# Feed-forward layers: a third seven-product unit in the later layers, weight sums partly by accumulating DMA, and a reworked step order and evacuation

A Trainium2 kernel in Tile, reviewed for correctness before it was run.

## The reference

~~~python
import jax
import jax.numpy as jnp
from jax import lax
import numpy as np
D_MODEL = 1024
BATCH = 1
SEQ = 256
DEPTH = 2
N_EVEN = (DEPTH + 1) // 2
N_ODD = DEPTH // 2
D_FF = 2816
RMS_EPS = 1e-6
MIX_WIDTH = D_MODEL
GMLP_WIDTH = MIX_WIDTH // 2
GMLP_GROUPS = 4
GMLP_GROUP_DIM = GMLP_WIDTH // GMLP_GROUPS
GMLP_CHUNK = 128
MOBA_WIDTH = MIX_WIDTH - GMLP_WIDTH
MOBA_HEAD_DIM = 128
MOBA_HEADS = MOBA_WIDTH // MOBA_HEAD_DIM
MOBA_BLOCK = 256
MOBA_TOPK = 3
MOBA_Q_CHUNK = 64
ROPE_THETA = 500000.0
ROT_DIM = MOBA_HEAD_DIM // 4
HYB_IN_WIDTH = 2 * GMLP_WIDTH + 3 * MOBA_WIDTH
CONV_WIDTH = 3
CONV_DIM = D_MODEL
NEG_INF = -1e30
kernel_name = 'hybrid_gmlp_moba_shortconv_macaron'
def rms_norm(x, g):
    xf = x.astype(jnp.float32)
    y = xf * lax.rsqrt(jnp.mean(xf * xf, axis=-1, keepdims=True) + RMS_EPS)
    return (y * g.astype(jnp.float32)).astype(x.dtype)
def swiglu(x, w_gate, w_up, w_down):
    return (jax.nn.silu(x @ w_gate) * (x @ w_up)) @ w_down
def partial_rotary(x, positions):
    half = ROT_DIM // 2
    inv_freq = ROPE_THETA ** (-jnp.arange(half, dtype=jnp.float32) / half)
    ang = positions.astype(jnp.float32)[..., None] * inv_freq
    cos = jnp.cos(ang)[:, :, None, :]
    sin = jnp.sin(ang)[:, :, None, :]
    xf = x.astype(jnp.float32)
    x1, x2, rest = xf[..., :half], xf[..., half:ROT_DIM], xf[..., ROT_DIM:]
    out = jnp.concatenate([x1 * cos - x2 * sin, x2 * cos + x1 * sin, rest], axis=-1)
    return out.astype(x.dtype)
def chunked_gmlp(u, v, v_norm, w_s, b_s):
    bsz, seq, _ = u.shape
    v = rms_norm(v, v_norm)
    v = v.reshape(bsz, seq // GMLP_CHUNK, GMLP_CHUNK, GMLP_GROUPS, GMLP_GROUP_DIM)
    causal = jnp.tril(jnp.ones((GMLP_CHUNK, GMLP_CHUNK), dtype=bool))
    w = jnp.where(causal, w_s, 0)
    mixed = jnp.einsum('gts,bnsgc->bntgc', w, v) + b_s.T[:, :, None]
    return u * mixed.reshape(bsz, seq, GMLP_WIDTH)
def moba_attention(q, k, v):
    bsz, seq, nh, hd = q.shape
    seq_p = -(-seq // MOBA_BLOCK) * MOBA_BLOCK
    pad = ((0, 0), (0, seq_p - seq), (0, 0), (0, 0))
    q, k, v = [jnp.pad(t, pad).transpose(0, 2, 1, 3) for t in (q, k, v)]
    nb = seq_p // MOBA_BLOCK
    k_blk = k.reshape(bsz, nh, nb, MOBA_BLOCK, hd)
    v_blk = v.reshape(bsz, nh, nb, MOBA_BLOCK, hd)
    k_mean = jnp.mean(k_blk.astype(jnp.float32), axis=3)
    n_sel = min(MOBA_TOPK, nb - 1)
    scale = hd ** -0.5
    nq = seq_p // MOBA_Q_CHUNK
    q_chunks = q.reshape(bsz, nh, nq, MOBA_Q_CHUNK, hd).transpose(2, 0, 1, 3, 4)
    gather_blocks = jax.vmap(jax.vmap(lambda blk, ix: blk[ix]))
    def one_chunk(args):
        qc, ci = args
        q0 = ci * MOBA_Q_CHUNK
        qblk = q0 // MOBA_BLOCK
        qpos = q0 + jnp.arange(MOBA_Q_CHUNK)
        qf = qc.astype(jnp.float32)
        k_own = lax.dynamic_index_in_dim(k_blk, qblk, axis=2, keepdims=False).astype(jnp.float32)
        v_own = lax.dynamic_index_in_dim(v_blk, qblk, axis=2, keepdims=False).astype(jnp.float32)
        kpos = qblk * MOBA_BLOCK + jnp.arange(MOBA_BLOCK)
        s_own = jnp.einsum('bhqd,bhkd->bhqk', qf, k_own) * scale
        s_own = jnp.where(kpos[None, :] <= qpos[:, None], s_own, NEG_INF)
        if n_sel > 0:
            gate = jnp.einsum('bhqd,bhnd->bhqn', qf, k_mean)
            gate = jnp.where(jnp.arange(nb) < qblk, gate, NEG_INF)
            _, sel = lax.top_k(gate, n_sel)
            valid = sel < qblk
            k_sel = gather_blocks(k_blk, sel).astype(jnp.float32)
            v_sel = gather_blocks(v_blk, sel).astype(jnp.float32)
            s_sel = jnp.einsum('bhqd,bhqnkd->bhqnk', qf, k_sel) * scale
            s_sel = jnp.where(valid[..., None], s_sel, NEG_INF)
            s_sel = s_sel.reshape(bsz, nh, MOBA_Q_CHUNK, n_sel * MOBA_BLOCK)
            p = jax.nn.softmax(jnp.concatenate([s_sel, s_own], axis=-1), axis=-1)
            p_sel = p[..., :n_sel * MOBA_BLOCK].reshape(bsz, nh, MOBA_Q_CHUNK, n_sel, MOBA_BLOCK)
            p_own = p[..., n_sel * MOBA_BLOCK:]
            out = (jnp.einsum('bhqnk,bhqnkd->bhqd', p_sel, v_sel)
                   + jnp.einsum('bhqk,bhkd->bhqd', p_own, v_own))
        else:
            p_own = jax.nn.softmax(s_own, axis=-1)
            out = jnp.einsum('bhqk,bhkd->bhqd', p_own, v_own)
        return out.astype(qc.dtype)
    out = lax.map(one_chunk, (q_chunks, jnp.arange(nq)))
    out = out.transpose(1, 0, 3, 2, 4).reshape(bsz, seq_p, nh, hd)[:, :seq]
    return out.reshape(bsz, seq, nh * hd)
def hybrid_ab_mixer(h, positions, w_in, v_norm, w_s, b_s, w_out):
    bsz, seq, _ = h.shape
    proj = h @ w_in
    cuts = [GMLP_WIDTH, 2 * GMLP_WIDTH, 2 * GMLP_WIDTH + MOBA_WIDTH, 2 * GMLP_WIDTH + 2 * MOBA_WIDTH]
    u, v_g, q, k, v = jnp.split(proj, cuts, axis=-1)
    a_out = chunked_gmlp(jax.nn.gelu(u), jax.nn.gelu(v_g), v_norm, w_s, b_s)
    heads = (bsz, seq, MOBA_HEADS, MOBA_HEAD_DIM)
    q = partial_rotary(q.reshape(heads), positions)
    k = partial_rotary(k.reshape(heads), positions)
    b_out = moba_attention(q, k, v.reshape(heads))
    return jnp.concatenate([a_out, b_out], axis=-1) @ w_out
def short_conv_mixer(h, w_in, conv_w, w_out):
    proj = h @ w_in
    b_gate, c_gate, xin = jnp.split(proj, 3, axis=-1)
    z = c_gate * xin
    y = lax.conv_general_dilated(z, conv_w[:, None, :], window_strides=(1,),
                                 padding=[(CONV_WIDTH - 1, 0)],
                                 dimension_numbers=('NWC', 'WIO', 'NWC'),
                                 feature_group_count=CONV_DIM)
    return (b_gate * y) @ w_out
def setup_inputs(seed: int = 0) -> dict:
    key = jax.random.key(seed)
    ks = jax.random.split(key, 16)
    def nrm(k, shape, fan_in):
        return jax.random.normal(k, shape, jnp.float32) * (fan_in ** -0.5)
    def gain(k, shape):
        return 1.0 + 0.02 * jax.random.normal(k, shape, jnp.float32)
    return {
        'x': jax.random.normal(ks[0], (BATCH, SEQ, D_MODEL), jnp.float32),
        'positions': jnp.broadcast_to(jnp.arange(SEQ, dtype=jnp.int32)[None, :], (BATCH, SEQ)),
        'ffn_norm': gain(ks[1], (DEPTH, 2, D_MODEL)),
        'ffn_w_gate': nrm(ks[2], (DEPTH, 2, D_MODEL, D_FF), D_MODEL),
        'ffn_w_up': nrm(ks[3], (DEPTH, 2, D_MODEL, D_FF), D_MODEL),
        'ffn_w_down': nrm(ks[4], (DEPTH, 2, D_FF, D_MODEL), D_FF),
        'mix_norm': gain(ks[5], (DEPTH, D_MODEL)),
        'hyb_w_in': nrm(ks[6], (N_EVEN, D_MODEL, HYB_IN_WIDTH), D_MODEL),
        'gmlp_v_norm': gain(ks[7], (N_EVEN, GMLP_WIDTH)),
        'gmlp_w_s': nrm(ks[8], (N_EVEN, GMLP_GROUPS, GMLP_CHUNK, GMLP_CHUNK), GMLP_CHUNK),
        'gmlp_b_s': 1.0 + 0.1 * jax.random.normal(ks[9], (N_EVEN, GMLP_GROUPS, GMLP_CHUNK), jnp.float32),
        'hyb_w_out': nrm(ks[10], (N_EVEN, MIX_WIDTH, D_MODEL), MIX_WIDTH),
        'conv_w_in': nrm(ks[11], (N_ODD, D_MODEL, 3 * CONV_DIM), D_MODEL),
        'conv_w': nrm(ks[12], (N_ODD, CONV_WIDTH, CONV_DIM), CONV_WIDTH),
        'conv_w_out': nrm(ks[13], (N_ODD, CONV_DIM, D_MODEL), CONV_DIM),
        'final_norm': gain(ks[14], (D_MODEL,)),
    }
def reference(x, positions, ffn_norm, ffn_w_gate, ffn_w_up, ffn_w_down, mix_norm,
              hyb_w_in, gmlp_v_norm, gmlp_w_s, gmlp_b_s, hyb_w_out,
              conv_w_in, conv_w, conv_w_out, final_norm):
    for layer in range(DEPTH):
        x = x + 0.5 * swiglu(rms_norm(x, ffn_norm[layer, 0]), ffn_w_gate[layer, 0],
                             ffn_w_up[layer, 0], ffn_w_down[layer, 0])
        h = rms_norm(x, mix_norm[layer])
        i = layer // 2
        if layer % 2 == 0:
            x = x + hybrid_ab_mixer(h, positions, hyb_w_in[i], gmlp_v_norm[i], gmlp_w_s[i],
                                    gmlp_b_s[i], hyb_w_out[i])
        else:
            x = x + short_conv_mixer(h, conv_w_in[i], conv_w[i], conv_w_out[i])
        x = x + 0.5 * swiglu(rms_norm(x, ffn_norm[layer, 1]), ffn_w_gate[layer, 1],
                             ffn_w_up[layer, 1], ffn_w_down[layer, 1])
    return rms_norm(x, final_norm)
_drawn_inputs = setup_inputs
def setup_inputs(seed=0):
    import zlib
    import numpy as np
    out = dict(_drawn_inputs(seed))
    spreads = {}
    factors = {'ffn_norm': 2.903, 'gmlp_v_norm': 24.603, 'final_norm': 8.257, 'gmlp_b_s': 3.157}
    for name, (base, spread) in spreads.items():
        noise = np.random.default_rng([zlib.crc32(name.encode()), seed]).standard_normal(out[name].shape)
        drawn = base * np.exp(spread * noise) if base else spread * noise
        out[name] = jnp.asarray(drawn.astype(out[name].dtype))
    for name, factor in factors.items():
        out[name] = (out[name] * factor).astype(out[name].dtype)
    return out
~~~

## The kernel before

This version passed the check below.

Parts that the change does not touch are left out, as marked.

~~~python
import math
from contextlib import ExitStack
import numpy as np
import concourse.bass as bass
import concourse.tile as tile
from concourse import mybir
from concourse._compat import with_exitstack
F32 = mybir.dt.float32
FR = mybir.dt.float32r
I32 = mybir.dt.int32
AF = mybir.ActivationFunctionType
ALU = mybir.AluOpType
AX = mybir.AxisListType
PSUM = bass.MemoryType.PSUM
P = 128
S = 256
NT = S // P
D = 1024
KB = D // P
FF = 2816
FB = FF // P
EPS = 1e-6
H = 4
HD = 128
HALF = 16
NEG = -1e30
RAW_BUFS = 5
HI_BUFS = 4
LO_BUFS = 4
AHEAD = 3
ORDERS = {"first": ((0, 1, 2, 4), (3,), "nnnsnnsnnsnnsnnsnnsnnsn"),
          "other": ((0, 2, 4), (1, 3), "nnsnsnsnssnsnsnsnsnssnsssn")}
class Item:
    def __init__(self, loads, split, sums=(), drop=None):
        self.loads, self.sums, self.split = loads, sums, split
        self.drop = [split] if drop is None else drop
class Weights:
    def __init__(self, nc, pool, items):
        self.nc, self.pool, self.items = nc, pool, items
        self.src = [load for item in items for load in item.loads]
        self.loaded = self.summed = self.highs = self.lows = self.used = 0
        self.raw, self.parts, self.queue = {}, {}, []
        self.free = [f"raw{i}" for i in range(RAW_BUFS)]
    def load_piece(self, i, s, e):
        name, src = self.src[i]
        if name not in self.raw:
            tag = self.free.pop(0)
            shape = [P, src[0].shape[1], sum(part.shape[2] for part in src)]
            self.raw[name] = self.pool.tile(shape, F32, tag=tag, bufs=1, name="raw"), tag
            self.loaded = i + 1
        at = 0
        for part in src:
            self.nc.sync.dma_start(self.raw[name][0][:, s:e, at:at + part.shape[2]], part[:, s:e])
            at += part.shape[2]
    def load(self):
        while self.loaded < len(self.src) and self.free:
            self.load_piece(self.loaded, 0, self.src[self.loaded][1][0].shape[1])
    def tile(self, i):
        return self.raw[self.items[i].split][0]
    def part(self, i, tag):
        parts = self.parts.setdefault(i, {})
        if tag not in parts:
            parts[tag] = self.pool.tile(list(self.tile(i).shape), FR, tag=tag,
                                        bufs=HI_BUFS if tag == "whi" else LO_BUFS, name=f"{tag}{i}")
        return parts[tag]
    def sums(self, n):
        while self.summed < min(len(self.items), n):
            for dst, x, y, op in self.items[self.summed].sums:
                self.nc.vector.tensor_tensor(self.raw[dst][0], self.raw[x][0], self.raw[y][0], op=op)
            self.summed += 1
    def high(self, i, s, e):
        self.nc.scalar.activation(self.part(i, "whi")[:, s:e], self.tile(i)[:, s:e], AF.Copy)
        self.highs = i + 1
    def low(self, i, s, e):
        hi, lo, raw = self.part(i, "whi"), self.part(i, "wlo"), self.tile(i)
        self.nc.vector.tensor_tensor(lo[:, s:e], raw[:, s:e], hi[:, s:e].bitcast(F32), op=ALU.subtract)
        self.lows = i + 1
        if e == raw.shape[1]:
            for name in self.items[i].drop:
                self.free.append(self.raw.pop(name)[1])
            self.load()
    def afterwards(self, fn):
        self.queue.append(fn)
    def catch_up(self):
        n = min(len(self.items), self.used + AHEAD)
        while self.highs < n:
            self.sums(self.highs + 1)
            self.high(self.highs, 0, self.tile(self.highs).shape[1])
        self.flush(min(len(self.items), self.used + AHEAD - 1))
        self.sums(self.used + AHEAD + 1)
    def flush(self, n=None):
        while self.lows < (self.highs if n is None else n):
            self.low(self.lows, 0, self.tile(self.lows).shape[1])
        queue, self.queue = self.queue, []
        for fn in queue:
            fn()
    def next(self, later=False):
        i = self.used
        self.used += 1
        if not later:
            self.catch_up()
        parts = self.parts.pop(i)
        return parts["whi"], parts["wlo"]
@with_exitstack
def block_kernel(ctx: ExitStack, tc: tile.TileContext, a, out):
    nc = tc.nc
    const = ctx.enter_context(tc.tile_pool(name="const", bufs=1))
    wpool = ctx.enter_context(tc.tile_pool(name="w", bufs=1))
    act = ctx.enter_context(tc.tile_pool(name="act", bufs=1))
    psum = ctx.enter_context(tc.tile_pool(name="psum", bufs=1, space=PSUM))
    ctx.enter_context(tc.manual_schedule())
    turns = {"ps": 0, "m": 0}
    def ps(i=None):
        if i is None:
            i = turns["ps"] = (turns["ps"] + 1) % 3
        return psum.tile([P, 2, 512], F32, tag=f"ps{i}", bufs=1, name="ps")
    def misc(i=None):
        if i is None:
            i = turns["m"] = (turns["m"] + 1) % 2
        return psum.tile([P, 512], F32, tag=f"m{i}", bufs=1, name="misc")
    def cols(w):
        return w.rearrange("(kb p) c -> p kb c", p=P)
    names = iter(range(1 << 20))
    def chunk(*src):
        name = next(names)
        return Item([(name, src)], name)
    def plain_unit(g, u, c):
        for k in range(0, KB, 4):
            for w in (g, u):
                yield chunk(w[:, k:k + 4, c])
    def sum_unit(g, u, c):
        b11, b12, b21, b22 = (next(names) for _ in range(4))
        lo, hi = slice(0, 4), slice(4, 8)
        yield Item([(b11, [u[:, lo, c]])], b11, drop=[])
        yield Item([(b12, [g[:, lo, c]])], b11, [(b11, b11, b12, ALU.subtract)], drop=[])
        yield Item([(b22, [g[:, hi, c]])], b11, [(b11, b11, b22, ALU.subtract)], drop=[])
        yield Item([], b22, drop=[])
        yield Item([], b12, [(b12, b12, b22, ALU.add)], drop=[b12, b22])
        yield Item([(b21, [u[:, hi, c]])], b21, drop=[])
        yield Item([], b11, [(b11, b11, b21, ALU.add)], drop=[b11, b21])
    def unit_cols(j):
        return slice(256 + j * 512, 256 + (j + 1) * 512)
    def ffn_items(l, s, natural):
        g, u, d = (cols(a[n][l, s]) for n in ("ffn_w_gate", "ffn_w_up", "ffn_w_down"))
        for k in range(0, KB, 4):
            yield chunk(g[:, k:k + 4, :256], u[:, k:k + 4, :256])
        plain, summed, order = ORDERS["other" if l or s else "first"]
        steps = {"n": (i for j in plain for i in plain_unit(g, u, unit_cols(j))),
                 "s": (i for j in summed for i in sum_unit(g, u, unit_cols(j)))}
        for c in order:
            yield next(steps[c])
        if natural:
            for c in range(2):
                for f in range(0, FB, 4):
                    yield chunk(d[:, f:min(f + 4, FB), c * 512:(c + 1) * 512])
        else:
            for dp in range(KB // 2):
                for f in range(0, FB, 8):
                    yield chunk(d[:, f:min(f + 8, FB), dp * 256:(dp + 1) * 256])
    def all_items():
        yield from ffn_items(0, 0, False)
        w = cols(a["hyb_w_in"][0])
        u = 0
        for c in (2, 3, 1, None, 4, None):
            if c is None:
                yield chunk(w[:, :, u * 256:(u + 1) * 256])
                u += 1
            else:
                for k in range(0, KB, 4):
                    yield chunk(w[:, k:k + 4, c * 512:(c + 1) * 512])
        w = cols(a["hyb_w_out"][0])
        for c in range(4):
            yield chunk(w[:, :, c * 256:(c + 1) * 256])
        yield from ffn_items(0, 1, False)
        yield from ffn_items(1, 0, False)
        w = cols(a["conv_w_in"][0])
        for c in range(4):
            for part in (1, 2, 0):
                yield chunk(w[:, :, part * 1024 + c * 256:part * 1024 + (c + 1) * 256])
        w = cols(a["conv_w_out"][0])
        for c in range(4):
            yield chunk(w[:, :, c * 256:(c + 1) * 256])
        yield from ffn_items(1, 1, True)
    W = Weights(nc, wpool, list(all_items()))
    ident = const.tile([P, P], F32, name="ident")
    nc.gpsimd.memset(ident, 0.0)
    nc.gpsimd.affine_select(out=ident, in_=ident, compare_op=ALU.not_equal, fill=1.0, base=0,
                            pattern=[[-1, P]], channel_multiplier=1)
    ones = const.tile([P, P], F32, name="ones")
    nc.vector.memset(ones, 1.0)
    causal = const.tile([P, NT * P], F32, name="causal")
    nc.gpsimd.memset(causal, 0.0)
    nc.gpsimd.affine_select(out=causal, in_=causal, compare_op=ALU.is_ge, fill=NEG, base=(NT - 1) * P,
                            pattern=[[-1, NT * P]], channel_multiplier=1)
    warm = const.tile([P, 1], F32, name="warm")
    gains = {}
    def gain_rows(dma, sources):
        rows = act.tile([P, P], F32, tag="rows", bufs=2, name="rows")
# ... lines 199 to 203 left out
        def columns():
            m = misc(1)
            nc.tensor.transpose(m[:, :P], rows, ident)
            g = const.tile([P, r0], F32, name=f"gains_{sources[0][0]}")
# ... lines 208 to 213 left out
    def gain(name, i):
        return gains[name][:, i:i + 1]
    def mm_t(dst, w, x, start, stop):
        whi, wlo = w
        nc.tensor.matmul(dst, whi, x, start=start, stop=False, skip_group_check=True)
        nc.tensor.matmul(dst[:, :S], wlo, x[:, :S], start=False, stop=stop, skip_group_check=True)
    def mm_run(dst, ws, xs, start, stop):
        n = len(xs)
        for k in range(0, n, 2):
            for i in (k, k + 1):
                nc.tensor.matmul(dst, ws[i][0], xs[i], start=start and i == 0, stop=False, skip_group_check=True)
            for i in (k, k + 1):
                nc.tensor.matmul(dst[:, :S], ws[i][1], xs[i][:, :S], start=False, stop=stop and i == n - 1,
                                 skip_group_check=True)
    def mm_s(dst, w, x, start, stop):
        whi, wlo = w
        nc.tensor.matmul(dst[:, :S], whi, x[:, :S], start=start, stop=False, skip_group_check=True)
        nc.tensor.matmul(dst[:, :S], whi, x[:, S:], start=False, stop=False, skip_group_check=True)
        nc.tensor.matmul(dst[:, :S], wlo, x[:, :S], start=False, stop=stop, skip_group_check=True)
    def mm_n(dst, x, w, start, stop):
        (whi, wlo), (xhi, xlo) = w, x
        nc.tensor.matmul(dst, xhi, whi, start=start, stop=False, skip_group_check=True)
        nc.tensor.matmul(dst, xhi, wlo, start=False, stop=False, skip_group_check=True)
        nc.tensor.matmul(dst, xlo, whi, start=False, stop=stop, skip_group_check=True)
    def rsqrt(dst, src, scale, bias=EPS):
        n = src.shape[-1]
        def tmp(name, dtype=F32):
            return act.tile([P, n], dtype, tag=f"rs_{name}{n}", bufs=1, name=f"rs_{name}")
        v, h, q, z = tmp("v"), tmp("h", I32), tmp("q"), tmp("z")
        nc.vector.tensor_scalar(v, src, scale, bias, op0=ALU.mult, op1=ALU.add)
        nc.vector.tensor_scalar(h, v.bitcast(I32), 1, None, op0=ALU.logical_shift_right)
        nc.vector.tensor_scalar(h, h, -1.0, float(0x5F1FFFF9), op0=ALU.mult, op1=ALU.add)
# ... lines 246 to 252 left out
        nc.vector.scalar_tensor_tensor(q, q, -10.0 / 3.0, q, op0=ALU.add, op1=ALU.mult)
        nc.vector.scalar_tensor_tensor(dst, q, 5.0, z, op0=ALU.add, op1=ALU.mult)
    def rsqrt_root(dst, src, scale, bias):
        v, q, y = (act.tile([P, 1], F32, tag=f"rr_{name}", bufs=1, name=f"rr_{name}") for name in "vqy")
        nc.scalar.activation(y, src, AF.Sqrt, scale=scale, bias=bias)
        nc.vector.tensor_scalar(v, src, scale, bias, op0=ALU.mult, op1=ALU.add)
        nc.vector.reciprocal(y, y)
        nc.vector.scalar_tensor_tensor(q, y, -0.5, y, op0=ALU.mult, op1=ALU.mult)
        nc.vector.tensor_tensor(q, q, v, op=ALU.mult)
        nc.vector.scalar_tensor_tensor(dst, q, 1.5, y, op0=ALU.add, op1=ALU.mult)
    def half(t, b):
        return t[:, b * S:(b + 1) * S]
    xT = [const.tile([P, 2 * S], F32, name=f"xT{c}") for c in range(KB // 2)]
    class Norm:
        def __init__(self, gain_of):
            self.gain_of = gain_of
            self.x = [None] * KB
            self.acc = act.tile([P, 2 * S], F32, tag="acc", bufs=1, name="acc")
            self.sums = self.rstd = self.rbc = None
        def parts(self, c, src):
            for b in range(2):
                d = 2 * c + b
                self.x[d] = act.tile([P, 2 * S], FR, tag=f"x{d}", name=f"x{d}")
                nc.scalar.activation(half(self.x[d], 0), half(src, b), AF.Copy, scale=self.gain_of(d))
            for b in range(2):
                d = 2 * c + b
                hi, lo = half(self.x[d], 0), half(self.x[d], 1)
                nc.vector.scalar_tensor_tensor(lo, half(src, b), self.gain_of(d), hi.bitcast(F32),
                                               op0=ALU.mult, op1=ALU.subtract)
        def squares(self, c):
            if c == 0:
                nc.scalar.activation(self.acc, xT[c], AF.Square)
            else:
                sq = act.tile([P, 2 * S], F32, tag="sq", bufs=2, name="sq")
                nc.scalar.activation(sq, xT[c], AF.Square)
                nc.vector.tensor_tensor(self.acc, self.acc, sq, op=ALU.add)
            if c == KB // 2 - 1:
                self.sums = act.tile([P, S], F32, tag="sums", bufs=1, name="sums")
                nc.vector.tensor_tensor(self.sums, half(self.acc, 0), half(self.acc, 1), op=ALU.add)
        def column(self):
            m = misc()
            for t in range(NT):
                nc.tensor.matmul(m[:, t:t + 1], self.sums[:, t * P:(t + 1) * P], ones[:, :1], start=True, stop=True)
            self.rstd = act.tile([P, NT], F32, tag="rstd", bufs=1, name="rstd")
            rsqrt(self.rstd, m[:, :NT], 1.0 / D)
            self.diag = act.tile([P, NT, P], F32, tag="sums", bufs=1, name="diag")
            for t in range(NT):
                nc.vector.tensor_scalar(self.diag[:, t], ident, self.rstd[:, t:t + 1], None, op0=ALU.mult)
        def broadcast(self):
            m = misc()
            nc.tensor.matmul(m[:, :S], ones, self.diag.rearrange("p t i -> p (t i)"), start=True, stop=True)
            self.rbc = act.tile([P, 1, S], F32, tag="rbc", bufs=1, name="rbc")
            nc.scalar.activation(self.rbc[:, 0], m[:, :S], AF.Copy)
            self.rbc2 = self.rbc.to_broadcast([P, 2, S])
    def x_at(norm, t, d):
        return tuple(half(norm.x[d], j)[:, t * P:(t + 1) * P] for j in range(2))
    def opening(norm, p, k, w):
        for t in range(NT):
            mm_n(p[:, t], x_at(norm, t, k), (w[0][:, k % 4], w[1][:, k % 4]), k == 0, k == KB - 1)
    def residual(norm, y, scale):
        for c in y:
# ... lines 314 to 316 left out
        for c in y:
            norm.parts(c, xT[c])
    def pair(t):
        return t.rearrange("p (b s) -> p b s", b=2)
    def big(name, dtype=F32):
        return act.tile([P, 2, 512], dtype, tag="h", bufs=11, name=name)
    def split(src, j, late=False):
        x = big(f"hx{j}", FR)
        hi, lo = x[:, :, :S], x[:, :, S:]
        nc.scalar.activation(hi, pair(src), AF.Copy)
        def low():
            nc.vector.tensor_tensor(lo, pair(src), hi.bitcast(F32), op=ALU.subtract)
        if late:
            W.afterwards(low)
        else:
            low()
        return [x[:, b] for b in range(2)]
    def copied(p, tag):
        r = act.tile([P, 2 * S], F32, tag=tag, bufs=2, name=tag)
        nc.scalar.activation(pair(r), p, AF.Copy)
        return r
    def added(p, tag):
# ... lines 339 to 341 left out
    def by_token(x, row, tag):
        r = x if len(x.shape) == 2 else act.tile([P, 2 * S], F32, tag=tag, bufs=2, name=tag)
        nc.vector.tensor_tensor(pair(r), pair(x) if len(x.shape) == 2 else x, row.to_broadcast([P, 2, S]),
                                op=ALU.mult)
        return r
    def wcol(w, k, c):
        return w[0][:, k, c * P:(c + 1) * P], w[1][:, k, c * P:(c + 1) * P]
    def t_step(tiles, k, x, start, stop, mm=mm_t):
        for w, p in tiles:
            for b in range(2):
                mm(p[:, b], wcol(w, k, b), x, start, stop)
    def open_pairs(xs, order=range(KB), mm=mm_t):
        tiles = [(W.next(later=i > 0), ps()) for i in range(2)]
        W.flush(W.used + 1)
        order = list(order)
        for k in order:
            t_step(tiles, k, xs[k], k == order[0], k == order[-1], mm)
        return [p for _, p in tiles]
    def t_pair(xs, mid=None, mm=None, p=None):
        w, p = W.next(), ps() if p is None else p
        for b in range(2):
            if b and mid is not None:
                mid()
            if mm is None:
                mm_run(p[:, b], [wcol(w, k, b) for k in range(len(xs))], xs, True, True)
                continue
            for k in range(len(xs)):
                mm(p[:, b], wcol(w, k, b), xs[k], k == 0, k == len(xs) - 1)
        return p
    def out_projection(h, norm, order):
        ys = open_pairs(h, order)
        W.catch_up()
        residual(norm, dict(enumerate(ys)), 1.0)
        done = range(2)
        for c in range(2, KB // 2):
# ... lines 377 to 382 left out
    class Sums:
        def __init__(self, norm):
            self.norm, self.parts = norm, []
        def gained(self):
            self.xg = [big(f"xg{k}").rearrange("p a (b s) -> p (a b) s", b=2) for k in range(2)]
            for d in range(KB):
                nc.scalar.activation(self.xg[d // 4][:, d % 4], half(xT[d // 2], d % 2), AF.Copy,
                                     scale=self.norm.gain_of(d))
            self.tmp = [big(f"xs{i}") for i in range(2)]
        def x(self, t, k):
            return self.xg[k][:, :, t * P:(t + 1) * P]
        def make(self, i):
            f = [self.tmp[j // 2][:, j % 2].rearrange("p (b i) -> p b i", b=4) for j in range(4)]
            if i == 0:
                nc.vector.tensor_tensor(f[0], self.x(1, 1), self.x(1, 0), op=ALU.subtract)
            elif i == 1:
                nc.vector.scalar_tensor_tensor(f[1], f[0], -1.0, self.x(0, 0), op0=ALU.mult, op1=ALU.subtract)
            elif i == 2:
                nc.vector.tensor_tensor(f[2], self.x(0, 1), f[1], op=ALU.add)
            else:
                nc.vector.tensor_tensor(f[3], self.x(1, 0), self.x(0, 0), op=ALU.subtract)
            r = big(f"xp{i}", FR)
            src = self.tmp[i // 2][:, i % 2]
            nc.scalar.activation(r[:, 0], src, AF.Copy)
            nc.vector.tensor_tensor(r[:, 1], src, r[:, 0].bitcast(F32), op=ALU.subtract)
            self.parts.append([[r[:, j, k * P:(k + 1) * P] for j in range(2)] for k in range(4)])
    room = {}
    def ffn(norm, nxt, hooks=None, opened=None, squares=None):
        h = [None] * FB
        later, free = [], [0]
        def run_later():
            fn = later.pop(0) if later else None
            if fn is not None:
                fn()
        def turn(v, f, q, m):
            for b in range(2):
                for t in range(NT):
                    o = (2 * q + b) * P
                    nc.tensor.transpose(m[:, b * S + t * P:b * S + (t + 1) * P], v[t][:, o:o + P], ident)
            h[f:f + 2] = split(m, f)
        def turned(v, f, n):
            fns = [lambda q=q: turn(v, f + 2 * q, q, misc(1 - q * free[0])) for q in range(2)]
            later.extend([None] * n + fns[:1] + [None] * (2 - n) + fns[1:])
        def times(u, t, dst, src):
            nc.vector.scalar_tensor_tensor(dst, u, norm.rstd[:, t:t + 1], src, op0=ALU.mult, op1=ALU.mult)
        def silu(dst, g, t):
            nc.scalar.activation(dst, g, AF.Silu, scale=norm.rstd[:, t:t + 1])
        def plain(f):
            p, s = [None, None], []
            for i in range(2):
                for j in range(2):
                    w = W.next()
                    if i == 0:
                        p[j] = ps((last + 2 + j) % 3)
                    for kk in range(4):
                        for t in range(NT):
                            mm_n(p[j][:, t], x_at(norm, t, 4 * i + kk), (w[0][:, kk], w[1][:, kk]), i + kk == 0, i + kk == 4)
                    if i and j == 0:
                        for t in range(NT):
                            s.append(act.tile([P, 512], F32, tag="ev_g", bufs=2, name="s"))
                            silu(s[t], p[0][:, t], t)
                    if i and j == 1:
                        v = [act.tile([P, 512], F32, tag="ev_u", bufs=2, name="v") for t in range(NT)]
                        for t in range(NT):
                            times(p[1][:, t], t, v[t], s[t])
                        turned(v, f, 1)
                    yield
        def summed(f):
            p, b = ps((last + 1) % 3), misc(0)
            a, c = p[:, 0], p[:, 1]
            if "sums" not in room:
                room["sums"] = act.tile([P, 4, 512], F32, tag="xn", bufs=1, name="r")
            p1, s0, s1 = (room["sums"][:, i] for i in range(3))
            def product(dst, x, first, last):
                w = W.next()
                for kk in range(4):
                    mm_n(dst, x(kk), (w[0][:, kk], w[1][:, kk]), first and kk == 0, last and kk == 3)
            def add(dst, x, y):
                nc.vector.tensor_tensor(dst, x, y, op=ALU.add)
            product(a, lambda k: x_at(norm, 0, k), True, True)
            nc.scalar.activation(p1, a, AF.Copy)
            yield
            product(c, lambda k: xs.parts[0][k], True, True)
            add(s1, p1, c)
            yield
            product(b, lambda k: xs.parts[1][k], True, True)
            add(s0, p1, b)
            yield
            product(c, lambda k: xs.parts[2][k], False, True)
            add(s0, s0, c)
            silu(s0, s0, 0)
            yield
            product(b, lambda k: xs.parts[3][k], False, True)
            add(s1, s1, b)
            silu(s1, s1, 1)
            yield
            product(a, lambda k: x_at(norm, 0, 4 + k), False, True)
            times(a, 0, s0, s0)
            yield
            product(b, lambda k: x_at(norm, 1, 4 + k), False, True)
            add(p1, p1, b)
            times(p1, 1, s1, s1)
            turned([s0, s1], f, 2)
            yield
        last = (turns["ps"] + (1 if opened is not None else 0)) % 3
        xs = Sums(norm)
        if opened is not None:
            p0 = opened
        else:
            p0 = ps()
            for k in range(KB):
                if k % 4 == 0:
                    w = W.next(later=k > 0)
                opening(norm, p0, k, w)
            W.flush(W.used + 2)
            xs.gained()
            xs.make(0)
            norm.column()
            xs.make(1)
        def first():
            s = act.tile([P, NT, S], F32, tag="ev_g", bufs=2, name="s")
            v = act.tile([P, NT, S], F32, tag="ev_u", bufs=2, name="v")
            for t in range(NT):
                silu(s[:, t], p0[:, t, :S], t)
            for t in range(NT):
                times(p0[:, t, S:], t, v[:, t], s[:, t])
            later.extend([None] * (opened is None) + [lambda: turn([v[:, t] for t in range(NT)], 0, 0, misc(1))])
        if opened is not None:
            head = {0: [squares], 1: [norm.column, first], 2: [xs.gained], 3: [lambda: xs.make(0)], 4: [lambda: xs.make(1)]}
        else:
            W.catch_up()
            head = {0: [first]}
        head[5], head[6] = [lambda: xs.make(2)], [lambda: xs.make(3)]
        turns["ps"] = (last + 1) % 3
        plain_units, sum_units, order = ORDERS["first" if opened is not None else "other"]
        steps = {"n": (i for j in plain_units for i in plain(2 + 4 * j)),
                 "s": (i for j in sum_units for i in summed(2 + 4 * j))}
        for i, kind in enumerate(order):
            next(steps[kind])
            run_later()
            for fn in head.get(i, ()):
                fn()
            if hooks and i in hooks:
                hooks[i]()
        rest = [fn for fn in later if fn is not None]
        later[:] = [None, lambda: [fn() for fn in rest[:-2]]] + rest[-2:]
        free[0] = 1
        if nxt is None:
            return h, run_later
        for c in range(KB // 2):
            y = ps()
            for f0 in range(0, FB, 8):
                w = W.next()
                for b in range(2):
                    run_later()
                    n = min(8, FB - f0)
                    mm_run(y[:, b], [wcol(w, i, b) for i in range(n)], h[f0:f0 + n], f0 == 0, f0 + n == FB)
            residual(nxt, {c: y}, 0.5)
# ... lines 541 to 543 left out
    def load_small():
# ... lines 545 to 548 left out
        pos = small["pos"] = const.tile([P, NT], I32, name="pos_i")
        nc.sync.dma_start(pos, a["positions"][0].rearrange("(t p) -> p t", p=P))
        invf = small["invf"] = const.tile([P, HALF], F32, name="invf")
        nc.sync.dma_start(invf, bass.AP(tensor=a["inv_freq"].tensor, offset=a["inv_freq"].offset,
                                        ap=[[0, P], [1, HALF]]))
        w_s = small["w"] = act.tile([P, H, P], F32, tag="sq", bufs=2, name="w_s")
        nc.sync.dma_start(w_s, a["gmlp_w_s"][0].rearrange("g t s -> t g s"))
        b_bc = small["b"] = act.tile([P, H, P], F32, tag="z", bufs=2, name="b_bc")
        nc.sync.dma_start(b_bc, bass.AP(tensor=a["gmlp_b_s"].tensor, offset=a["gmlp_b_s"].offset,
                                        ap=[[0, P], [P, H], [1, P]]))
        nc.gpsimd.affine_select(out=w_s, in_=w_s, compare_op=ALU.is_ge, fill=0.0, base=0,
                                pattern=[[0, H], [-1, P]], channel_multiplier=1)
    def v3(x):
        return x.rearrange("p (t i) -> p t i", t=NT)
    def angles():
        n = NT * HALF
        def tmp(name):
            return const.tile([P, n], F32, name=name)
        posf = const.tile([P, NT, 1], F32, name="posf")
# ... lines 568 to 579 left out
        nc.vector.tensor_scalar(kh, kh, -big_c, 2.0 ** 11, op0=ALU.add, op1=ALU.mult)
        nc.vector.tensor_tensor(kl, k, kh, op=ALU.subtract)
        for m, c in ((kh, c1), (kl, c1), (kh, c2), (kl, c2), (k, c3)):
            nc.vector.scalar_tensor_tensor(ang, m, -c, ang, op0=ALU.mult, op1=ALU.add)
        lim = 3.1415925
        nc.vector.tensor_scalar(ang, ang, lim, -lim, op0=ALU.min, op1=ALU.max)
        ng = tmp("ang_c")
        nc.vector.scalar_tensor_tensor(ng, ang, -1.0, ang, op0=ALU.mult, op1=ALU.max)
        nc.vector.tensor_scalar(ng, ng, -1.0, math.pi / 2, op0=ALU.mult, op1=ALU.add)
        small["ang"] = ang, ng
    def sines():
        ang, ng = small["ang"]
        sn, cs = (const.tile([P, NT * HALF], F32, name=name) for name in ("sin1", "cos1"))
# ... lines 593 to 595 left out
    def tables():
        sn, cs = small["sc"]
        cc = const.tile([P, NT, 1, 2, HALF], F32, name="cos2")
        ss = const.tile([P, NT, 1, 2, HALF], F32, name="sin2")
# ... lines 600 to 604 left out
    def turn_small():
        wp = misc(1)
        for g in range(H):
            nc.tensor.transpose(wp[:, g * P:(g + 1) * P], small["w"][:, g], ident)
        w_t = small["wt"] = act.tile([P, H, P], F32, tag="z", bufs=2, name="w_t")
        nc.scalar.activation(w_t.rearrange("p g t -> p (g t)"), wp, AF.Copy)
    turn = gain_rows(nc.scalar, [("ffn", a["ffn_norm"].rearrange("l s (b p) -> (l s b) p", p=P))])
    nc.scalar.activation(warm, ones[:, :1], AF.Silu)
    xin = act.tile([P, NT, D], F32, tag="xn", bufs=1, name="xin")
# ... lines 614 to 626 left out
    def idle(p, n):
        for _ in range(n):
            nc.tensor.matmul(p, ones, ones, start=True, stop=True)
    idle(misc()[:, :P], 8)
    turn()
    norm = Norm(lambda d: gain("ffn", d))
    opened, p = ps(), ps()
    turned = []
    def turn_x(c, p):
        for b in range(2):
            for t in range(NT):
                nc.tensor.transpose(p[:, b * S + t * P:b * S + (t + 1) * P],
                                    xin[:, t, (2 * c + b) * P:(2 * c + b + 1) * P], ident)
        turned.append(p)
    def split_w(i, s, e):
        W.high(i, s, e)
        W.low(i, s, e)
    def open_block(k):
        opening(norm, opened, k, [W.part(k // 4, tag) for tag in ("whi", "wlo")])
    turn_x(0, misc())
    idle(p[:, 1, :P], 6)
    nc.vector.tensor_copy(W.part(0, "whi")[:, 0:1], W.tile(0)[:, 0:1])
    W.low(0, 0, 1)
    norm.parts(0, turned[0])
    split_w(0, 1, 2)
    open_block(0)
    turn_x(1, misc())
    norm.parts(1, turned[1])
    open_block(1)
    turn_x(2, p[:, 0])
    split_w(0, 2, 4)
    norm.parts(2, turned[2])
    open_block(2)
    open_block(3)
    turn_x(3, p[:, 1])
    split_w(1, 0, 2)
    norm.parts(3, turned[3])
    split_w(1, 2, 4)
    for k in range(4, KB):
        open_block(k)
    for _ in range(2):
        W.next(later=True)
    for c in (2, 3):
        nc.vector.tensor_copy(xT[c], turned[c])
    W.high(2, 0, 4)
    W.low(2, 0, 4)
# ... lines 673 to 687 left out
    def project(i, mid=None):
# ... lines 689 to 698 left out
        return p
    def scaled(p, name, func=AF.Copy):
        r = big(name)
        for t in range(NT):
            nc.scalar.activation(r[:, t], p[:, t], func, scale=norm.rstd[:, t:t + 1])
        return [r[:, t] for t in range(NT)]
    def rotary(xs):
        cc, ss = small["rot"]
        for t, x in enumerate(xs):
            v = x.rearrange("p (h e) -> p h e", h=H)
            rot = v[:, :, :2 * HALF].rearrange("p h (j i) -> p h j i", j=2)
            ta = act.tile([P, H, 2, HALF], F32, tag="rot_a", bufs=2, name="rot_a")
            tb = act.tile([P, H, 2, HALF], F32, tag="rot_b", bufs=2, name="rot_b")
# ... lines 712 to 715 left out
            nc.vector.tensor_tensor(rot, ta, tb, op=ALU.add)
    def heads_t(xs, name, i):
        r, p = big(name), hps(i)
        for t, x in enumerate(xs):
# ... lines 720 to 739 left out
    ssq = act.tile([P, NT], F32, tag="ssq", name="ssq")
    for t in range(NT):
        junk = act.tile([P, 512], F32, tag="ev_g", bufs=2, name="junk")
# ... lines 743 to 745 left out
    def scores():
# ... lines 747 to 756 left out
        for pr, sp, t, n in ((pr0[:, 0], s0p, 0, 4), (pr1[:, 0], s1p[:, 0], 1, 2), (pr1[:, 1], s1p[:, 1], 1, 2)):
# ... lines 758 to 761 left out
            mx = act.tile([P, H], F32, tag="mx", bufs=3, name="mx")
            sm = act.tile([P, H], F32, tag="sm", bufs=3, name="sm")
# ... lines 764 to 769 left out
        r2 = act.tile([P, NT], F32, tag="vrstd", name="vrstd")
# ... lines 771 to 777 left out
    def gate(p):
        u = act.tile([P, 2 * S], F32, tag="ev_u", bufs=2, name="u")
# ... lines 780 to 856 left out
    def convolve(c, cp, xp, r2):
        z = act.tile([P, 2, S + 2], F32, tag="z", bufs=2, name="z")
# ... lines 859 to 883 left out
    r2bc = act.tile([P, S], F32, tag="sums", bufs=1, name="r2bc")[:, None, :]
# ... lines 885 to 898 left out
    g_bc = [act.tile([P, 512], F32, tag="z", bufs=2, name=f"g_bc{c}") for c in range(2)]
# ... lines 900 to 915 left out
    xn = act.tile([P, NT, D], F32, tag="xn", bufs=1, name="xn")
    def down(y, w, f0, fs, t, lo, hi):
        ts_ = slice(t * P, (t + 1) * P)
        for f in fs:
            mm_n(y, tuple(half(h[f], j)[:, ts_] for j in range(2)), (w[0][:, f - f0, lo:hi], w[1][:, f - f0, lo:hi]),
                 f == 0, f == FB - 1)
    def finish(y, t, lo, hi, part):
        o = xn[:, t, lo:hi]
        nc.vector.scalar_tensor_tensor(o, y, 0.5, o, op0=ALU.mult, op1=ALU.add)
        junk = act.tile([P, 512], F32, tag="ev_g", bufs=2, name="junk")
        nc.scalar.activation(junk[:, :hi - lo], o, AF.Square, accum_out=part)
    def gained(t, lo, hi):
        nc.vector.tensor_tensor(xn[:, t, lo:hi], xn[:, t, lo:hi], g_bc[lo // 512][:, lo % 512:(hi - 1) % 512 + 1], op=ALU.mult)
    sums = [act.tile([P, 4], F32, tag="ssq_f", bufs=2, name=f"ssq_f{t}") for t in range(NT)]
    base = [act.tile([P, 1], F32, tag="base", bufs=2, name=f"base{t}") for t in range(NT)]
    rf = [act.tile([P, 1], F32, tag="rfin", bufs=2, name=f"rfin{t}") for t in range(NT)]
# ... lines 932 to 954 left out
    for t in range(NT):
        for j, (y, lo, hi) in enumerate(y1[t]):
# ... lines 957 to 964 left out
            else:
                rsqrt_root(rf[t], sums[t][:, 1 + j:2 + j], 1.0 / D, base[t])
                o = act.tile([P, 512], F32, tag="sq", bufs=2, name="out_a")
                nc.scalar.activation(o, xn[:, t, :512], AF.Copy, scale=rf[t])
                nc.sync.dma_start(out[0, t * P:(t + 1) * P, :512], o)
                o = act.tile([P, 512], F32, tag="ev_u", bufs=2, name="out_b")
# ... lines 971 to 975 left out
_INS = ["x", "positions", "ffn_norm", "ffn_w_gate", "ffn_w_up", "ffn_w_down", "mix_norm", "hyb_w_in", "gmlp_v_norm",
        "gmlp_w_s", "gmlp_b_s", "hyb_w_out", "conv_w_in", "conv_w", "conv_w_out", "final_norm"]
def kernel(**inputs):
# ... lines 979 to 982 left out
    def give(name, v):
        arrays[f"in_{name}"] = v
        args[name] = nc.dram_tensor(f"in_{name}", v.shape, mybir.dt.from_np(v.dtype), kind="ExternalInput").ap()
# ... lines 986 to 988 left out
    out = nc.dram_tensor("out", (1, S, D), F32, kind="ExternalOutput").ap()
# ... lines 990 to 994 left out
~~~

## The change

The three later feed-forward layers now run three of their five column units with the seven-product scheme instead of two, which saves TensorE work. Two of the weight sums move off VectorE: an accumulating DMA from GpSimd adds the second DRAM block onto a raw tile already in SBUF, and raw slots are freed earlier. More of the product sums stay in PSUM, and consecutive units alternate PSUM banks and one staging row so that they can run back to back. A `before` table keeps an in-place weight sum behind the low split that still reads the old value.

~~~diff
--- before.py
+++ after.py
@@ -28,19 +28,21 @@
 HI_BUFS = 4
 LO_BUFS = 4
 AHEAD = 3
 ORDERS = {"first": ((0, 1, 2, 4), (3,), "nnnsnnsnnsnnsnnsnnsnnsn"),
-          "other": ((0, 2, 4), (1, 3), "nnsnsnsnssnsnsnsnsnssnsssn")}
+          "other": ((0, 4), (1, 2, 3), "nnsssnssnsssssnssnsssssnssnss")}
 class Item:
-    def __init__(self, loads, split, sums=(), drop=None):
-        self.loads, self.sums, self.split = loads, sums, split
+    def __init__(self, loads, split, sums=(), drop=None, more=((), ())):
+        self.loads, self.sums, self.split, self.more = loads, sums, split, more
         self.drop = [split] if drop is None else drop
 class Weights:
     def __init__(self, nc, pool, items):
         self.nc, self.pool, self.items = nc, pool, items
         self.src = [load for item in items for load in item.loads]
         self.loaded = self.summed = self.highs = self.lows = self.used = 0
         self.raw, self.parts, self.queue = {}, {}, []
+        self.before = [max((j for j in range(i) if items[j].split == item.split), default=-1) if item.sums else -1
+                       for i, item in enumerate(items)]
         self.free = [f"raw{i}" for i in range(RAW_BUFS)]
     def load_piece(self, i, s, e):
         name, src = self.src[i]
         if name not in self.raw:
@@ -63,28 +65,35 @@
             parts[tag] = self.pool.tile(list(self.tile(i).shape), FR, tag=tag,
                                         bufs=HI_BUFS if tag == "whi" else LO_BUFS, name=f"{tag}{i}")
         return parts[tag]
     def sums(self, n):
-        while self.summed < min(len(self.items), n):
+        while self.summed < min(len(self.items), n) and self.before[self.summed] < self.lows:
             for dst, x, y, op in self.items[self.summed].sums:
                 self.nc.vector.tensor_tensor(self.raw[dst][0], self.raw[x][0], self.raw[y][0], op=op)
+            self.add_more(self.items[self.summed].more[0])
             self.summed += 1
+    def add_more(self, more):
+        for dst, src in more:
+            self.nc.gpsimd.dma_start(self.raw[dst][0], src, accum_op=ALU.add)
     def high(self, i, s, e):
         self.nc.scalar.activation(self.part(i, "whi")[:, s:e], self.tile(i)[:, s:e], AF.Copy)
         self.highs = i + 1
     def low(self, i, s, e):
         hi, lo, raw = self.part(i, "whi"), self.part(i, "wlo"), self.tile(i)
         self.nc.vector.tensor_tensor(lo[:, s:e], raw[:, s:e], hi[:, s:e].bitcast(F32), op=ALU.subtract)
         self.lows = i + 1
         if e == raw.shape[1]:
+            self.add_more(self.items[i].more[1])
             for name in self.items[i].drop:
                 self.free.append(self.raw.pop(name)[1])
             self.load()
     def afterwards(self, fn):
         self.queue.append(fn)
     def catch_up(self):
         n = min(len(self.items), self.used + AHEAD)
         while self.highs < n:
+            if self.before[self.highs] >= self.lows:
+                self.flush(self.before[self.highs] + 1)
             self.sums(self.highs + 1)
             self.high(self.highs, 0, self.tile(self.highs).shape[1])
         self.flush(min(len(self.items), self.used + AHEAD - 1))
         self.sums(self.used + AHEAD + 1)
@@ -131,14 +140,14 @@
     def sum_unit(g, u, c):
         b11, b12, b21, b22 = (next(names) for _ in range(4))
         lo, hi = slice(0, 4), slice(4, 8)
         yield Item([(b11, [u[:, lo, c]])], b11, drop=[])
-        yield Item([(b12, [g[:, lo, c]])], b11, [(b11, b11, b12, ALU.subtract)], drop=[])
-        yield Item([(b22, [g[:, hi, c]])], b11, [(b11, b11, b22, ALU.subtract)], drop=[])
-        yield Item([], b22, drop=[])
-        yield Item([], b12, [(b12, b12, b22, ALU.add)], drop=[b12, b22])
-        yield Item([(b21, [u[:, hi, c]])], b21, drop=[])
-        yield Item([], b11, [(b11, b11, b21, ALU.add)], drop=[b11, b21])
+        yield Item([(b12, [g[:, lo, c]])], b11, [(b11, b11, b12, ALU.subtract)], [], ([(b12, g[:, hi, c])], ()))
+        yield Item([(b22, [g[:, hi, c]])], b11, [(b11, b11, b22, ALU.subtract)], [], ((), [(b11, u[:, hi, c])]))
+        yield Item([], b22)
+        yield Item([], b12)
+        yield Item([(b21, [u[:, hi, c]])], b21)
+        yield Item([], b11)
     def unit_cols(j):
         return slice(256 + j * 512, 256 + (j + 1) * 512)
     def ffn_items(l, s, natural):
         g, u, d = (cols(a[n][l, s]) for n in ("ffn_w_gate", "ffn_w_up", "ffn_w_down"))
@@ -419,11 +428,11 @@
                 for t in range(NT):
                     o = (2 * q + b) * P
                     nc.tensor.transpose(m[:, b * S + t * P:b * S + (t + 1) * P], v[t][:, o:o + P], ident)
             h[f:f + 2] = split(m, f)
-        def turned(v, f, n):
+        def turned(v, f, n, m):
             fns = [lambda q=q: turn(v, f + 2 * q, q, misc(1 - q * free[0])) for q in range(2)]
-            later.extend([None] * n + fns[:1] + [None] * (2 - n) + fns[1:])
+            later.extend([None] * n + fns[:1] + [None] * m + fns[1:])
         def times(u, t, dst, src):
             nc.vector.scalar_tensor_tensor(dst, u, norm.rstd[:, t:t + 1], src, op0=ALU.mult, op1=ALU.mult)
         def silu(dst, g, t):
             nc.scalar.activation(dst, g, AF.Silu, scale=norm.rstd[:, t:t + 1])
@@ -444,46 +453,46 @@
                     if i and j == 1:
                         v = [act.tile([P, 512], F32, tag="ev_u", bufs=2, name="v") for t in range(NT)]
                         for t in range(NT):
                             times(p[1][:, t], t, v[t], s[t])
-                        turned(v, f, 1)
+                        turned(v, f, 1, 1)
                     yield
-        def summed(f):
-            p, b = ps((last + 1) % 3), misc(0)
-            a, c = p[:, 0], p[:, 1]
+        def summed(i, f):
+            p = ps((last + 1) % 3)
+            a, b, c = (misc(0), p[:, 0], p[:, 1]) if i % 2 == 0 else (p[:, 0], misc(0), p[:, 1])
             if "sums" not in room:
                 room["sums"] = act.tile([P, 4, 512], F32, tag="xn", bufs=1, name="r")
-            p1, s0, s1 = (room["sums"][:, i] for i in range(3))
+            p1, s0, s1 = (room["sums"][:, j] for j in (0, 1, 2 + i % 2))
             def product(dst, x, first, last):
                 w = W.next()
                 for kk in range(4):
                     mm_n(dst, x(kk), (w[0][:, kk], w[1][:, kk]), first and kk == 0, last and kk == 3)
-            def add(dst, x, y):
-                nc.vector.tensor_tensor(dst, x, y, op=ALU.add)
-            product(a, lambda k: x_at(norm, 0, k), True, True)
-            nc.scalar.activation(p1, a, AF.Copy)
+            def add(dst, y):
+                nc.vector.tensor_tensor(dst, dst, y, op=ALU.add)
+            product(b, lambda k: x_at(norm, 0, k), True, True)
+            nc.scalar.activation(p1, b, AF.Copy)
             yield
             product(c, lambda k: xs.parts[0][k], True, True)
-            add(s1, p1, c)
+            nc.scalar.activation(s1, c, AF.Copy)
             yield
-            product(b, lambda k: xs.parts[1][k], True, True)
-            add(s0, p1, b)
+            product(b, lambda k: xs.parts[1][k], False, True)
+            nc.scalar.activation(s0, b, AF.Copy)
             yield
             product(c, lambda k: xs.parts[2][k], False, True)
-            add(s0, s0, c)
+            add(s0, c)
             silu(s0, s0, 0)
             yield
             product(b, lambda k: xs.parts[3][k], False, True)
-            add(s1, s1, b)
+            add(s1, b)
             silu(s1, s1, 1)
             yield
-            product(a, lambda k: x_at(norm, 0, 4 + k), False, True)
-            times(a, 0, s0, s0)
+            product(a, lambda k: x_at(norm, 0, 4 + k), True, True)
+            add(p1, a)
+            times(p1, 0, s0, s0)
             yield
             product(b, lambda k: x_at(norm, 1, 4 + k), False, True)
-            add(p1, p1, b)
-            times(p1, 1, s1, s1)
-            turned([s0, s1], f, 2)
+            times(b, 1, s1, s1)
+            turned([s0, s1], f, 1, 0)
             yield
         last = (turns["ps"] + (1 if opened is not None else 0)) % 3
         xs = Sums(norm)
         if opened is not None:
@@ -511,13 +520,14 @@
             head = {0: [squares], 1: [norm.column, first], 2: [xs.gained], 3: [lambda: xs.make(0)], 4: [lambda: xs.make(1)]}
         else:
             W.catch_up()
             head = {0: [first]}
-        head[5], head[6] = [lambda: xs.make(2)], [lambda: xs.make(3)]
+        for i, at in zip((2, 3), (5, 6) if opened is not None else (2, 4)):
+            head.setdefault(at, []).append(lambda i=i: xs.make(i))
         turns["ps"] = (last + 1) % 3
         plain_units, sum_units, order = ORDERS["first" if opened is not None else "other"]
         steps = {"n": (i for j in plain_units for i in plain(2 + 4 * j)),
-                 "s": (i for j in sum_units for i in summed(2 + 4 * j))}
+                 "s": (i for n, j in enumerate(sum_units) for i in summed(n, 2 + 4 * j))}
         for i, kind in enumerate(order):
             next(steps[kind])
             run_later()
             for fn in head.get(i, ()):
~~~

## The check

The check is the build for the chip, then a run in the instruction-level simulator with its race detector on. The run must end, and the outputs must be finite and agree with the reference within bounds. The ways it can end:

A. it passes
B. a data race: two accesses to the same memory (SBUF, PSUM or DRAM) that nothing orders, a PSUM bank conflict among them
C. a semaphore race: a wait that different increments can meet, or an increment or clear that is not ordered with a wait and can change what the wait sees
D. deadlock or hang: instructions wait on each other for ever, whether the build finds the cycle, the simulator stops, or the run times out
E. NaN or inf turns up in an output or on the way
F. wrong values: finite, but they differ from the reference by more than the check allows
G. a read of memory that was never written or still holds another tile's data, or an access out of bounds
H. the build refuses the kernel: no space, an operand or instruction that the hardware rules do not allow, or a check of the builder such as low-precision accumulation
I. the chip stops the program with an error

## The review, before the run

**Algebra (safe).** With u as B11/B21 and g as B12/B22, `b11` becomes B11, B11−B12, B11−B12−B22, and then +B21 by DMA. `b12` becomes B12+B22 by DMA. Bank `b` collects M0+M2+M4+M6, `c` collects M1+M3, and `a` holds M5. The sums s0 = M0+M2+M1+M3, s1 = M1+M0+M2+M4, p1+a = M0+M5 and final `b` expand to the right gate and up values.

**In-place weight sums (safe).** In the new order, s0, s1 and s2 of a unit are adjacent. `catch_up` flushes to `self.before[self.highs] + 1` before it sums, so `low` of the previous `b11` is issued first. `sums` stops on `self.before[self.summed] < self.lows`.

**Accumulating DMA (safe).** The Trainium skill's page "DMA: Bandwidth & Descriptors" allows accumulation only from GpSimd, and the code issues it there. Source and destination are both [128, 4, 512] F32. The DMA on `b12` follows its DVE reader, and the one on `b11` follows `low` of item 2. Tile orders both, and the later `high` as well.

**Raw slots (safe).** At the peak, `b11`, `b12`, `b22` and two plain chunks fill all 5. The low of the next plain chunk frees room for `b21` before it is needed. At most four whi and four wlo tiles are live.

**PSUM (safe).** `a`, `b` and `c` are separate banks. Each first product has start=True, including the M5 product on `a`. Even units first write `misc(0)` at M5. Odd units hold it from M0 to M6. In the step loop the transposes use `misc(1)`, since `free[0]` is 0.

**Tag "h", 11 slots (safe).** Before the last M4 at step 25, at most seven hx tiles and four xp tiles are live. hx18 is first written at step 27, after the xp tiles' last read.

**Staging rows `room["sums"]` (least trust).** The rows are `for j in (0, 1, 2 + i % 2)`. So `s1` alternates between rows 2 and 3, but `s0` is row 1 in every unit. The transposes of `[s0, s1]` are deferred through `later`, which pops one entry per step, after `next(steps[kind])`.

Trace of "nnsssnssnsssssnssnsssssnssnss":
- Step 8 is the fourth n. The plain unit appends [None, f0, None, f1], and None is popped.
- Step 9 pops f0, leaving [None, f1].
- Step 10 is M6 of the first summed unit. `turned([s0, s1], f, 1, 0)` appends [None, g0, g1], making [None, f1, None, g0, g1]. None is popped.
- Step 11 (M0 of the second unit) pops f1.
- Step 12 (M1, writes row 3) pops None.
- Step 13 (M2 of the second unit) first runs `nc.scalar.activation(s0, b, AF.Copy)`, which writes row 1. Only then is g0 popped.
- Step 14 pops g1.

Both g0 and g1 transpose `v[0]`, which is row 1. By then it holds the second unit's M0+M2, not the first unit's gated product. With an empty queue they would have run at steps 11 and 12, before the overwrite; the plain unit's f1 and the Nones put them two steps late.

Tile orders accesses as the code emits them, so this is neither a race nor a deadlock. The transposes wait for the new copy and read it. h[6:10] for tokens 0–127 is therefore finite but wrong in all three later layers. That is 4 of 22 blocks of the hidden vector, far beyond rounding.

The second-to-third hand-over is clean: M6 is step 19, g0 is 20, g1 is 21, and row 1 is rewritten at 22. The first layer has only one summed unit.

**Layer tail.** `later` becomes [None, f1, g0, g1]. In the transposed down projection, h[14:16] arrives just before its use at f0=8, b=0, and h[16:18] one call later. In the last layer, `xn` shares tag "xn" with `room["sums"]`, whose last reads move from the second `run_later` call to the fourth. If hidden code writes `xn` between those calls, the slot could deadlock at build.

**Numerics.** One more seven-product unit in fp32 hi/lo adds only small error.

Chances: A 6%, B 3%, C 1%, D 8%, E 1%, F 76%, G 2%, H 3%, I 0%.

Forecast: F

## The result

The version gave wrong values.

~~~text
output 0 (1, 256, 1024): relative error 8.109e-01 (under 2e-2 is asked for); farthest at (0, 50, 198): 25.653316497802734 for -23.54304313659668
~~~

## The repair

A later version passed the same check. Against the failing version:

~~~diff
--- before.py
+++ after.py
@@ -425,19 +425,19 @@
                 fn()
         def turn(v, f, q, m):
             for b in range(2):
                 for t in range(NT):
                     o = (2 * q + b) * P
                     nc.tensor.transpose(m[:, b * S + t * P:b * S + (t + 1) * P], v[t][:, o:o + P], ident)
             h[f:f + 2] = split(m, f)
         def turned(v, f, n, m):
             fns = [lambda q=q: turn(v, f + 2 * q, q, misc(1 - q * free[0])) for q in range(2)]
-            later.extend([None] * n + fns[:1] + [None] * m + fns[1:])
+            later.extend([None] * (n if not later else 0) + fns[:1] + [None] * m + fns[1:])
         def times(u, t, dst, src):
             nc.vector.scalar_tensor_tensor(dst, u, norm.rstd[:, t:t + 1], src, op0=ALU.mult, op1=ALU.mult)
         def silu(dst, g, t):
             nc.scalar.activation(dst, g, AF.Silu, scale=norm.rstd[:, t:t + 1])
         def plain(f):
             p, s = [None, None], []
             for i in range(2):
                 for j in range(2):
                     w = W.next()
@@ -448,19 +448,19 @@
                             mm_n(p[j][:, t], x_at(norm, t, 4 * i + kk), (w[0][:, kk], w[1][:, kk]), i + kk == 0, i + kk == 4)
                     if i and j == 0:
                         for t in range(NT):
                             s.append(act.tile([P, 512], F32, tag="ev_g", bufs=2, name="s"))
                             silu(s[t], p[0][:, t], t)
                     if i and j == 1:
                         v = [act.tile([P, 512], F32, tag="ev_u", bufs=2, name="v") for t in range(NT)]
                         for t in range(NT):
                             times(p[1][:, t], t, v[t], s[t])
-                        turned(v, f, 1, 1)
+                        turned(v, f, 1, 1 if opened is not None else 0)
                     yield
         def summed(i, f):
             p = ps((last + 1) % 3)
             a, b, c = (misc(0), p[:, 0], p[:, 1]) if i % 2 == 0 else (p[:, 0], misc(0), p[:, 1])
             if "sums" not in room:
                 room["sums"] = act.tile([P, 4, 512], F32, tag="xn", bufs=1, name="r")
             p1, s0, s1 = (room["sums"][:, j] for j in (0, 1, 2 + i % 2))
             def product(dst, x, first, last):
                 w = W.next()
~~~

## Which parts matter

Each of these was run through the same check:

- only the part of the repair at lines 434 to 434 (from `later.extend([None] * n + fns[:1] + [None] * m + fns[1:])`) of the failing version: gave wrong values ("output 0 (1, 256, 1024): relative error 7.105e-01 (under 2e-2 is asked for); farthest at (0, 4, 691): -21.93915367126465 for 13.589454650878906")
- only the part of the repair at lines 457 to 457 (from `turned(v, f, 1, 1)`) of the failing version: gave wrong values ("output 0 (1, 256, 1024): relative error 7.105e-01 (under 2e-2 is asked for); farthest at (0, 4, 691): -21.93915367126465 for 13.589454650878906")

## Why

The fault is a staging row that is overwritten before its deferred reader is emitted. Each seven-product unit keeps its token-0–127 result in `s0` until two deferred turns transpose it. The line `p1, s0, s1 = (room["sums"][:, j] for j in (0, 1, 2 + i % 2))` alternates only `s1`. Every unit's `s0` is row 1. The transposes wait in `later`, and `run_later()` takes one entry after each `next(steps[kind])`.

In the order "nnsssnssnsssssnssnsssssnssnss", counted from 0, the first summed unit has steps 2, 3, 4, 6, 7, 9 and 10. The second has 11, 12, 13, 15, 16, 18 and 19. The second unit's third product, at step 13, runs `nc.scalar.activation(s0, b, AF.Copy)` and so rewrites row 1. Call the plain unit's two turns f0 and f1, and the first summed unit's g0 and g1. Both g0 and g1 must be popped by step 12.

In the failing version:
- Step 8: `turned(v, f, 1, 1)` queues None, f0, None, f1, and None is popped.
- Step 9: f0 is popped.
- Step 10: `turned([s0, s1], f, 1, 0)` queues None, g0, g1 behind None, f1, and None is popped.
- Step 11: f1 is popped.
- Step 12: None is popped.
- Step 13: row 1 is rewritten, and then g0 is popped.
- Step 14: g1 is popped.

So g0 and g1 transpose the second unit's M0+M2, neither gated nor scaled, in place of the first unit's gated product. That unit has j = 1 and f = 6, so h[6:10] is wrong for tokens 0–127 in each layer that uses the "other" order. The values are finite. The reads follow the copy in code order, so they are ordered after it, and the tool reports only wrong values. The farthest point, token 50, lies in the damaged half.

The repair has two lines, and the part runs show that both are needed.
- Line 434 alone drops the leading None when the queue is not empty. Step 10 then leaves f1, g0, g1. They run at 11, 12 and 13, so g1 still follows the overwrite.
- Line 457 alone removes the None between f0 and f1. Step 10 pops f1 and leaves None, g0, g1. Again g0 runs at 12 and g1 at 13.

In both cases only h[8:10] is wrong. This fits the two messages being identical: 7.105e-01, the same place and the same value.

With both lines, step 9 pops f0, step 10 pops f1, step 11 g0 and step 12 g1. Row 1 is rewritten one step later. The condition `1 if opened is not None else 0` leaves the plain unit's spacing in the first layer as it was. That layer has a single summed unit, so no later unit in it rewrites row 1.

The values are cured for this order, but by timing with no step to spare. The single row for `s0` remains, and one more entry ahead of g1 would bring the fault back. Alternating `s0` as well would put off its rewrite to the unit after next, as for `s1`, and so loosen the dependence on step counts. It needs a fifth row in `room["sums"]`, and whether SBUF has the space is not shown (not run).

The hand-over from the second unit to the third was already clean: g0 at 20, g1 at 21, rewrite at 22. The weight sums by accumulating DMA, the bank alternation and the `before` table are unchanged in the version that passes, so they did not cause this failure. The evidence does not derive the figure 8.109e-01, nor each layer's share of it.

## On a chip

Yes: the instructions are emitted in the wrong order, so a chip would transpose the overwritten row and return finite wrong outputs with nothing to report. This rests on the code.

## The review in hindsight

The forecast, F, was right, and so was the cause. The deciding step was to simulate the `later` queue through the new order string instead of trusting the counts passed to `turned`. The review noted that "`s0` is row 1 in every unit" and then found that step 13 "writes row 1. Only then is g0 popped."

Its trace of steps 8 to 14, its count of two steps of delay and its range h[6:10] for tokens 0–127 agree with the part runs. Shortening the queue by one entry still failed, and by two passed. The clean hand-over from the second unit to the third is also consistent with the repair.

The 8% for a deadlock on the "xn" slot rested on left-out code, and the failing version ran to its end. One small gap is that the trace begins at step 8 without showing the queue empty there. It is: the opening unit's turn is popped at step 2.

## What to carry to other kernels

When work is deferred through a queue that is served once per step, simulate the queue over the whole new order and compare the step of each deferred read with the step at which its buffer is rewritten. Include entries left behind by other producers: here two leftover entries put the reads two steps late, and removing only one of them still failed. When some staging rows are alternated between consecutive units, check the lifetime of every row that is not. Dependencies tracked in code order do not catch this, because the late read is properly ordered after the wrong write.
